# A change to a kernel

A Trainium2 kernel in Tile. Each change is traced through the code before it is run; then its result is given, and at the end why.

## The inputs

From the reference program:

~~~python
D_MODEL = 1024
BATCH = 1
SEQ = 512
DEPTH = 1
N_HEADS = 8
HEAD_DIM = 64
N_KV = 2
GQA = N_HEADS // N_KV
CMP_BLOCK = 32
CMP_STRIDE = 16
SLC_BLOCK = 64
N_SLC = 16
WINDOW = 512
Q_BLOCK = 128
SLC_Q_BLOCK = 64
FORCE_SCORE = 1e4
SCALE = 1.0 / math.sqrt(HEAD_DIM)
CONV_WIDTH = D_MODEL
CONV_K = 3
D_FF = 4 * D_MODEL
EPS = 1e-6
NEG_INF = -1e30
QW = N_HEADS * HEAD_DIM
KVW = N_KV * HEAD_DIM
SPLITS = (QW, KVW, KVW, KVW, KVW, KVW, KVW, 3 * N_HEADS,
          CONV_WIDTH, CONV_WIDTH, CONV_WIDTH, D_MODEL, D_MODEL)
PROJ_WIDTH = sum(SPLITS)
SPLIT_POINTS = tuple(int(v) for v in np.cumsum(SPLITS)[:-1])
kernel_name = "hybrid_nsa_shortconv_gated_block"
_drawn_inputs = setup_inputs
def setup_inputs(seed: int = 0) -> dict:
    key = jax.random.key(seed)
    ks = jax.random.split(key, 16)
    nrm = jax.random.normal
    L = DEPTH
    return {
        "x": nrm(ks[0], (BATCH, SEQ, D_MODEL), jnp.float32),
        "norm1_g": 1.0 + 0.1 * nrm(ks[1], (L, D_MODEL), jnp.float32),
        "w_in": nrm(ks[2], (L, D_MODEL, PROJ_WIDTH), jnp.float32) * D_MODEL ** -0.5,
        "q_norm_g": 1.0 + 0.1 * nrm(ks[3], (L, HEAD_DIM), jnp.float32),
        "k_norm_g": 1.0 + 0.1 * nrm(ks[4], (L, 3, HEAD_DIM), jnp.float32),
        "cmp_pos_k": 0.1 * nrm(ks[5], (L, CMP_BLOCK, HEAD_DIM), jnp.float32),
        "cmp_pos_v": 0.1 * nrm(ks[6], (L, CMP_BLOCK, HEAD_DIM), jnp.float32),
        "w_cmp_k": nrm(ks[7], (L, CMP_BLOCK * HEAD_DIM, HEAD_DIM), jnp.float32) * (CMP_BLOCK * HEAD_DIM) ** -0.5,
        "w_cmp_v": nrm(ks[8], (L, CMP_BLOCK * HEAD_DIM, HEAD_DIM), jnp.float32) * (CMP_BLOCK * HEAD_DIM) ** -0.5,
        "conv_w": nrm(ks[9], (L, CONV_K, CONV_WIDTH), jnp.float32) * CONV_K ** -0.5,
        "w_branch_a": nrm(ks[10], (L, QW, D_MODEL), jnp.float32) * QW ** -0.5,
        "w_branch_b": nrm(ks[11], (L, CONV_WIDTH, D_MODEL), jnp.float32) * CONV_WIDTH ** -0.5,
        "w_out": nrm(ks[12], (L, D_MODEL, D_MODEL), jnp.float32) * D_MODEL ** -0.5,
        "norm2_g": 1.0 + 0.1 * nrm(ks[13], (L, D_MODEL), jnp.float32),
        "w_up": nrm(ks[14], (L, D_MODEL, D_FF), jnp.float32) * D_MODEL ** -0.5,
        "w_down": nrm(ks[15], (L, D_FF, D_MODEL), jnp.float32) * D_FF ** -0.5,
    }
def setup_inputs(seed=0):
    import zlib
    import numpy as np
    out = dict(_drawn_inputs(seed))
    spreads = {}
    factors = {'q_norm_g': 3.747, 'k_norm_g': 4.887, 'cmp_pos_k': 8.0}
    for name, (base, spread) in spreads.items():
        noise = np.random.default_rng([zlib.crc32(name.encode()), seed]).standard_normal(out[name].shape)
        drawn = base * np.exp(spread * noise) if base else spread * noise
        out[name] = __import__('jax').numpy.asarray(drawn.astype(out[name].dtype))
    for name, factor in factors.items():
        out[name] = (out[name] * factor).astype(out[name].dtype)
    return out
~~~

## The kernel

This version passes the check below. Parts that the changes do not touch are left out, as marked.

~~~python
from contextlib import ExitStack
import concourse.bass as bass
import concourse.tile as tile
from concourse import mybir
F32 = mybir.dt.float32
F32R = mybir.dt.float32r
AF = mybir.ActivationFunctionType
ALU = mybir.AluOpType
AX = mybir.AxisListType
PSUM = bass.MemoryType.PSUM
P = 128
S = 512
DM = 1024
NH = 8
HD = 64
NT = S // P
NKO = DM // P
NFF = 4 * DM // P
EPS = 1e-6
NEG = -1.0e30
WMAX = 1024
Q0, KC0, VC0, KS0, VS0, KW0, VW0, G0 = 0, 512, 640, 768, 896, 1024, 1152, 1280
CB0, CC0, CX0, GA0, GB0 = 1304, 2328, 3352, 4376, 5400
C_POSK, C_POSV, C_GQ, C_GK, C_CW = 0, 16, 32, 33, 36
C_QS, C_SL, C_DD, C_DR, C_DC, C_MK, C_ID = 60, 68, 76, 588, 1100, 1228, 1356
C_G1 = C_ID + P
C_ALL = C_G1 + NKO
class Weights:
    def __init__(self, nc, raw, hl, flat, plan):
        self.nc, self.raw, self.hl, self.flat = nc, raw, hl, flat
        self.plan = plan
        self.at = 0
        self.loaded = {}
        self.parts = {}
        self.nl = 0
        self.wide = 1 << 30
        self.home = {}
        self.depth = 2
        self.step = 0
        self.ns = 0
    def dram(self, n):
        src = self.flat[self.at : self.at + P * n].rearrange("(p n) -> p n", p=P)
        self.at += P * n
        return src
    def load_to(self, i):
        while self.nl <= min(i, len(self.plan) - 1):
            e = self.plan[self.nl]
            n = e.shape[1]
            t = self.raw.tile([P, WMAX], F32, name="w_raw", tag="w_raw")
            for v in [slice(0, 512), slice(512, n)] if self.nl == 0 else [slice(0, n)]:
                self.nc.sync.dma_start(t[:, v], e[:, v])
            self.loaded[self.nl] = t[:, :n]
            self.nl += 1
    def split_step(self):
        nc, k = self.nc, self.ns
        if k >= len(self.plan):
            return
        if self.step == 0:
            self.load_to(k)
            pool = self.home.get(k, self.hl)
            hi = pool.tile([P, WMAX], F32R, name="w_hi", tag="w_hi")
            lo = pool.tile([P, WMAX], F32R, name="w_lo", tag="w_lo")
            self.parts[k] = (hi, lo)
        hi, lo = self.parts[k]
        t = self.loaded[k]
        n = t.shape[1]
        if k >= self.wide:
            v = slice(0, n)
        else:
            v = slice(0, n // 2) if self.step < 2 else slice(n // 2, n)
        if self.step % 2 == 0:
            nc.scalar.activation(hi[:, v], t[:, v], AF.Copy)
        else:
            nc.vector.tensor_tensor(lo[:, v], t[:, v], hi[:, v].bitcast(F32), ALU.subtract)
        self.step = (self.step + 1) % (2 if k >= self.wide else 4)
        if self.step == 0:
            self.loaded.pop(k)
            self.ns += 1
            self.load_to(self.ns + self.depth)
    def split_to(self, i):
        while self.ns <= min(i, len(self.plan) - 1):
            self.split_step()
    def get(self, i):
        self.split_to(i)
        return self.parts[i]
def layer(tc, flat, sizes, x, cst, wck, wcv, g2, out):
    nc = tc.nc
    top = ExitStack()
    def pool(name, bufs=1, psum=False, side=None, dram=False):
        kw = dict(name=name, bufs=bufs, reuse_waits="tile")
        if psum:
            kw["space"] = PSUM
        if dram:
            kw["space"] = bass.MemoryType.DRAM
        if side:
            kw["side"] = side
        es = ExitStack()
        p = es.enter_context(tc.tile_pool(**kw))
        return p, es.close
# ... lines 100 to 104 left out
    qkv, close_qkv = pool("qkv")
    sp, close_sp = pool("sp", side="right")
    pre, close_pre = pool("pre")
    ps_t, close_ps_t = pool("ps_t", 2, psum=True, side="left")
    ps_tr, close_ps_tr = pool("ps_tr", 2, psum=True, side="left")
    ps_acc, close_ps_acc = pool("ps_acc0", 4, psum=True, side="left")
    W = Weights(nc, wraw, whl, flat, [])
    W.plan = [W.dram(n) for n in sizes]
    dr, close_dr = pool("dr", dram=True)
    sums = []
    W.wide = len(W.plan)
    for g in range(4):
        for what in ("u", "d"):
            b11, b12, b21, b22 = (W.dram(2048) for _ in range(4))
            t1, t2, t3, t4 = t = [
                dr.tile([P, 2048], F32, name=f"t{what}{k + 1}_{g}") for k in range(4)
            ]
            sums.append([[m[:, v : v + 1024] for m in (b11, b12, b22, b21, *t)]
                         for v in (0, 1024)])
            def half(c, *ms):
                return [m[:, c * 1024 : (c + 1) * 1024] for m in ms]
            if what == "d":
                for m in (b11, b21, t1, t2, b22, t3, t4):
                    W.plan += half(0, m) + half(1, m)
            elif g:
                for c in range(2):
                    W.plan += half(c, b11, t1, t2, b22, t3, b21, t4)
            else:
                W.plan += half(0, b11, b21) + half(1, b11, b21) + half(0, t1) + half(1, t1) + half(0, t2, b22, t3)
                W.plan += half(1, t2) + half(0, t4) + half(1, t3, b22, t4)
    xs = [sp.tile([P, DM], F32, name=f"x{c}") for c in range(NT)]
    busy = sp.tile([P, 256], mybir.dt.int32, name="busy")
    nc.gpsimd.iota(busy, [[17749, 256]], base=1065353216, channel_multiplier=7001)
    busy = busy.bitcast(F32)
    cs = qkv.tile([P, C_ID], F32, name="cs")
    q_ss = qkv.tile([P, NT, NH], F32, name="q_ss")
    k_ss = qkv.tile([P, NT, 4], F32, name="k_ss")
    gq8 = qkv.tile([P, NH], F32, name="gq8")
    cst_s = qkv.tile([P, NT, NH], F32, name="cst_s")
    nst = qkv.tile([P, 4, 2, NT], F32, name="nst")
    qkv.tile([P, 56], F32, name="even")
    ident_g1 = cp.tile([P, P + NKO], F32, name="ident_g1")
    ident, g1t = ident_g1[:, :P], ident_g1[:, P:]
    warm_eps = cp.tile([P, 2], F32, name="warm_eps")
    warm, eps = warm_eps[:, 0:1], warm_eps[:, 1:2]
    nc.vector.memset(warm, 1.0)
    nc.vector.memset(eps, EPS)
    nc.scalar.activation(warm, warm, AF.Sqrt)
    def load_x(c):
        nc.sync.dma_start(xs[c], x[c * P : (c + 1) * P, :])
    nc.sync.dma_start(xs[0][:, :512], x[0:P, :512])
    nc.scalar.dma_start(ident_g1, cst[:, C_ID:])
    W.load_to(1)
    load_x(1)
    nc.sync.dma_start(xs[0][:, 512:], x[0:P, 512:])
    W.load_to(3)
    wck_t = pre.tile([P, 16, HD], F32, name="wck_t")
    wcv_t = pre.tile([P, 16, HD], F32, name="wcv_t")
    junk = sp.tile([P, DM], F32, name="junk")
    tx = sp.tile([P, DM], F32, name="tx")
    st1 = cp.tile([P, NT], F32, name="st1")
    xh = xtp.tile([P, NKO, S], F32R, name="xh")
    xl = xtp.tile([P, NKO, S], F32R, name="xl")
    def rms_scale(dst, ss, n):
        nc.scalar.activation(dst, ss, AF.Sqrt, scale=1.0 / n, bias=eps[: dst.shape[0]])
        nc.vector.reciprocal(dst, dst)
    idle = ps_acc.tile([P, 512], F32, name="acc", tag="acc")
    for _ in range(3):
        nc.tensor.matmul(idle[:, :256], busy[:, :P], busy, start=True, stop=True)
    g1p = [ps_t.tile([P, 512], F32, name="g1p", tag="acc") for _ in range(2)]
    for ko in range(NKO):
        o = ko % 4 * P
        nc.tensor.transpose(
            g1p[ko // 4][:, o : o + P], g1t[:, ko : ko + 1].to_broadcast([P, P]), ident
        )
    def norm_half(c, b):
        v = slice(b * 512, b * 512 + 512)
        nc.vector.scalar_tensor_tensor(
            xs[c][:, v], xs[c][:, v], st1[:, c : c + 1], g1p[b], op0=ALU.mult, op1=ALU.mult
        )
    def square(c):
        nc.scalar.activation(junk, xs[c], AF.Square, accum_out=st1[:, c : c + 1])
    def scale_rows(c):
        for b in range(2):
            norm_half(c, b)
    first = [ps_acc.tile([P, 4, P], F32, name="acc", tag="acc") for _ in range(2)]
    def first_square(b, ss):
        v = slice(b * 512, b * 512 + 512)
        nc.scalar.activation(junk[:, v], xs[0][:, v], AF.Square, accum_out=ss)
    def first_rows(b):
        v = slice(b * 512, b * 512 + 512)
        nc.vector.tensor_tensor(xs[0][:, v], xs[0][:, v], g1p[b], ALU.mult)
        for k in range(4):
            ko = 4 * b + k
            nc.tensor.transpose(first[b][:, k, :], xs[0][:, ko * P : (ko + 1) * P], ident)
    def part(c, b, src):
        return xh[:, 4 * b : 4 * b + 4, c * P : (c + 1) * P], xl[:, 4 * b : 4 * b + 4, c * P : (c + 1) * P], src[b]
    def high(c, b, src):
        h, _, m = part(c, b, src)
        nc.scalar.activation(h, m, AF.Copy)
    def low(c, b, src):
        h, l, m = part(c, b, src)
        nc.vector.tensor_tensor(l, m, h.bitcast(F32), ALU.subtract)
    def parts(c, src):
        for b in range(2):
            high(c, b, src)
            low(c, b, src)
    def blocks(m):
        return [m[:, b * 512 : b * 512 + 512].rearrange("p (k t) -> p k t", t=P) for b in range(2)]
    def transposed(src):
        pts = []
        for b in range(2):
            pt = ps_tr.tile([P, 4, P], F32, name="ptr", tag="tr")
            for k in range(4):
                ko = 4 * b + k
                nc.tensor.transpose(pt[:, k, :], src[:, ko * P : (ko + 1) * P], ident)
            pts.append(pt)
        return pts
    def scale_blocks(c, dst, src):
        row = busy[:, c * P : (c + 1) * P].unsqueeze(1).to_broadcast([P, 4, P])
        for d, m in zip(dst, src):
            nc.vector.tensor_tensor(d, m, row, ALU.mult)
    def mm3(ps, a, b, start, stop, **kw):
        nc.tensor.matmul(ps, a[0], b[0], start=start, stop=False, **kw)
        nc.tensor.matmul(ps, a[0], b[1], start=False, stop=False, **kw)
        nc.tensor.matmul(ps, a[1], b[0], start=False, stop=stop, **kw)
    q_sb = pre.tile([P, NT, 512], F32, name="q_sb")
    sq = pre.tile([P, 512], F32, name="sq")
    first_square(0, st1[:, 0:1])
    first_rows(0)
    W.split_step()
    high(0, 0, first)
    W.split_step()
    low(0, 0, first)
    W.split_to(0)
    load_x(2)
    load_x(3)
    nc.sync.dma_start(cs, cst[:, :C_ID])
    nc.sync.dma_start(wck_t, wck.rearrange("p (l e) -> p l e", e=HD))
    nc.sync.dma_start(wcv_t, wcv.rearrange("p (l e) -> p l e", e=HD))
    W.split_step()
    W.split_step()
    for b in range(2):
        v = slice(b * 512, b * 512 + 512)
        nc.vector.tensor_tensor(tx[:, v], xs[1][:, v], g1p[b], ALU.mult)
    W.split_to(1)
    first_square(1, warm)
    nc.gpsimd.tensor_tensor(st1[:, 0:1], st1[:, 0:1], warm, ALU.add)
    def xpart(ko, c):
        t = slice(c * P, (c + 1) * P)
        return xh[:, ko, t], xl[:, ko, t]
    q_ps = {}
    def q_product(c, ko, order=((0, 0), (0, 1), (1, 0))):
        if c not in q_ps:
            q_ps[c] = ps_acc.tile([P, 512], F32, name="acc", tag="acc")
        hl = W.get(ko // 2)
        w = slice(ko % 2 * 512, ko % 2 * 512 + 512)
        x2 = xpart(ko, c)
        for i, j in order:
            nc.tensor.matmul(
                q_ps[c], x2[i], hl[j][:, w],
                start=ko == 0 and (i, j) == (0, 0), stop=ko == NKO - 1 and (i, j) == order[-1],
            )
    late = ((0, 0), (1, 0), (0, 1))
    def q_products(c, kp):
        for ko in (2 * kp, 2 * kp + 1):
            q_product(c, ko)
    def q_finish(c):
        ps = q_ps[c]
        r = 1.0 if c > 1 else st1[:, c : c + 1]
        nc.scalar.activation(q_sb[:, c, :], ps, AF.Copy, scale=r)
        nc.scalar.activation(sq, ps, AF.Square, scale=r)
        nc.vector.tensor_reduce(
            q_ss[:, c, :], sq.rearrange("p (h d) -> p h d", d=HD), AX.X, ALU.add
        )
    q_product(0, 0)
    q_product(0, 1, late)
    q_product(0, 2, late)
    q_product(0, 3, late[:2])
    second = transposed(tx)
    q_product(0, 3, late[2:])
    high(1, 0, second)
    low(1, 0, second)
    high(1, 1, second)
    q_products(1, 0)
    first_rows(1)
    W.split_to(2)
    high(0, 1, first)
    low(0, 1, first)
    low(1, 1, second)
    q_products(1, 1)
    W.split_to(3)
    q_products(0, 2)
    square(1)
    square(2)
    rms_scale(st1[:, 0:3], st1[:, 0:3], DM)
    scale_rows(2)
    for dst, src in zip(blocks(tx), second):
        nc.scalar.activation(dst, src, AF.Copy)
    q_products(1, 2)
    pt = ps_tr.tile([P, 4, P], F32, name="ptr", tag="tr")
    for c in range(2):
        nc.tensor.transpose(pt[:, c, :], st1[:, c : c + 1].to_broadcast([P, P]), ident)
    nc.scalar.activation(busy, pt[:, 0:2, :].rearrange("p c t -> p (c t)"), AF.Copy)
    scale_blocks(0, blocks(xs[0]), first)
    square(3)
    rms_scale(st1[:, 3:4], st1[:, 3:4], DM)
    q_products(0, 3)
    parts(2, transposed(xs[2]))
    scale_rows(3)
    q_finish(0)
    q_products(1, 3)
    q_finish(1)
    q_products(2, 0)
    parts(0, blocks(xs[0]))
    q_products(2, 1)
    parts(3, transposed(xs[3]))
    scale_blocks(1, blocks(tx), blocks(tx))
    parts(1, blocks(tx))
    for c, kp in ((2, 2), (2, 3), (3, 0), (3, 1), (3, 2), (3, 3)):
        q_products(c, kp)
        if c == 3 and kp < 3:
            W.split_to(4 + kp)
        if kp == 3:
            q_finish(c)
    rms_scale(q_ss, q_ss, HD)
    for c in range(NT):
        v = q_sb[:, c, :].rearrange("p (h d) -> p h d", d=HD)
        (nc.gpsimd if c % 2 else nc.vector).tensor_tensor(
            v, v, q_ss[:, c, :].unsqueeze(2).to_broadcast([P, NH, HD]), ALU.mult
        )
    close_sp()
    W.depth = 4
    zp, close_zp = pool("zp", side="right")
    cvp, close_cvp = pool("cvp", 2, side="right")
    def sums_late(u):
        for (k, m), (k2, m2) in zip(((4, 0), (6, 1), (5, 2), (7, 3)), ((4, 1), (6, 2), (5, 4), (7, 5))):
            for h in u:
                nc.scalar.dma_start(h[k], h[m])
                nc.gpsimd.dma_start(h[k2], h[m2], accum_op=ALU.add)
                yield
    def sums_by_dma(sets):
        for u in sets:
            for k, m in ((4, 0), (6, 1), (5, 2), (7, 3)):
                for h in u:
                    nc.sync.dma_start(h[k], h[m])
                    yield
            for k, m in ((4, 1), (6, 2), (5, 4), (7, 5)):
                for h in u:
                    nc.gpsimd.dma_start(h[k], h[m], accum_op=ALU.add)
                    yield
    def sums_by_dve(sets, bufs):
        jobs = [h for u in sets for h in u] + [None]
        move = nc.sync.dma_start
        def add(a, b):
            nc.vector.tensor_tensor(a, a, b, ALU.add)
# ... lines 361 to 376 left out
    def background(steps, pace):
        for _ in bg[0]:
            pass
        bg[:] = steps, pace, 0.0
    def tick(us):
        bg[2] += us
        while bg[2] >= bg[1]:
            bg[2] -= bg[1]
            next(bg[0], None)
# ... lines 386 to 389 left out
    def later(k, fn):
        due.append((pos[0] + k, fn))
    def slot(us=None):
        pos[0] += 1
        tick(each[0] if us is None else us)
        for d in [d for d in due if d[0] <= pos[0]]:
            due.remove(d)
            d[1]()
        if items and items[0][0] <= pos[0]:
            items.pop(0)[1]()
    def drain():
        while items or due:
            slot(0)
    def tile_t(ci, rhs, nko, psp, tag="acc"):
        ps = psp.tile([P, S], F32, name="acc", tag=tag)
        tile_t_into(ps, ci, rhs, nko)
        return ps
    def tile_t_into(ps, ci, rhs, nko, n0=0, n1=S, ahead=2):
        hi, lo = W.get(ci)
        for ko in range(nko):
            w = slice(ko * P, (ko + 1) * P)
            mm3(
                ps[:, n0:n1],
# ... lines 413 to 417 left out
            if W.ns <= ci + ahead and ko % 2 == 0:
                W.split_step()
            slot()
        W.split_to(ci + ahead)
    KAB = {}
    for nm in ("ka", "kb", "va", "vb"):
        KAB[nm] = pre.tile([P, 8, 2, 32], F32, name=nm)
        if nm[1] == "b":
            nc.gpsimd.memset(KAB[nm][:, :, :, 31:32], 0.0)
    def cmp_rows(ps, nm, cpos):
        k = 0
        for half, ab in enumerate("ab"):
            dst = KAB[nm + ab]
            n = 32 - half
            for g in range(2):
                for par in range(2):
                    o = slice(par * HD, (par + 1) * HD)
                    src = ps[g * HD : (g + 1) * HD, :].rearrange(
                        "d (c l two) -> d two l c", two=2, l=8
# ... lines 437 to 446 left out
    kn = pre.tile([P, NT, 4, 2, HD], F32, name="kn")
    gates = cp.tile([P, NT, 24], F32, name="gates")
    V = qkv.tile([P, NT, 4, 2, HD], F32R, name="V")
    KS1 = [qkv.tile([P, 2 * S], F32R, name=f"KS1_{i}") for i in range(2)]
    KS2 = [qkv.tile([P, 2 * S], F32R, name=f"KS2_{i}") for i in range(2)]
    QS = [qkv.tile([P, S], F32R, name=f"QS_{h}") for h in range(NH)]
    nc.vector.tensor_scalar(
        gq8, cs[:, C_QS : C_QS + NH], cs[:, C_GQ : C_GQ + 1], None, op0=ALU.mult
    )
    def q_item(hp):
        pt = ps_tr.tile([P, 4, P], F32, name="ptr", tag="tr")
        for c in range(NT):
            nc.tensor.transpose(pt[:, c, :], q_sb[:, c, hp * P : (hp + 1) * P], ident)
        flat_pt = pt.rearrange("p c t -> p (c t)")
        both = []
        for e in range(2):
            h = 2 * hp + e
            a, b = slice(e * HD, (e + 1) * HD), slice((1 - e) * HD, (2 - e) * HD)
            both.append((h, a, b, gq8[a, h : h + 1]))
        for h, a, _, sc in both:
            nc.scalar.activation(QS[h][a, :], flat_pt[a, :], AF.Copy, scale=sc)
        for h, a, b, sc in both:
            nc.vector.scalar_tensor_tensor(
                QS[h][b, :], flat_pt[a, :], sc, QS[h][a, :].bitcast(F32),
                op0=ALU.mult, op1=ALU.subtract,
            )
    def k_item(i):
        br, g = i // 2, i % 2
        pt = ps_tr.tile([P, 4, P], F32, name="ptr", tag="tr")
        for c in range(NT):
            nc.tensor.transpose(
                pt[:, c if br else NT - 1 - c, :],
                kn[:, c, i, :, :].rearrange("p a d -> p (a d)"),
                ident,
            )
        flat_pt = pt.rearrange("p c t -> p (c t)")
# ... lines 483 to 485 left out
        nc.vector.scalar_tensor_tensor(
            k2, flat_pt, sc, k1.bitcast(F32), op0=ALU.mult, op1=ALU.subtract
        )
    kcn = pre.tile([64, 2, HD], F32, name="kcn")
    vcn = pre.tile([64, 2, HD], F32R, name="vcn")
    kc_ss = pre.tile([64, 1], F32, name="kc_ss")
    KC = qkv.tile([P, 2, 2, 32], F32R, name="KC")
    VC = qkv.tile([P, 2, 2, HD], F32R, name="VC")
    nc.gpsimd.memset(VC.bitcast(F32), 0.0)
    def compress(ps, nm, w):
        for l in range(16):
            src = KAB[nm + "ab"[l // 8]][:, l % 8, :, :].rearrange("p g c -> p (g c)")
            nc.tensor.matmul(ps, src, w[:, l, :], start=(l == 0), stop=(l == 15))
    def cmp_k():
        ps = ps_tr.tile([P, S], F32, name="ptr", tag="tr")
        compress(ps[:64, :HD], "k", wck_t)
        nc.scalar.activation(kcn[:, 0, :], ps[:64, :HD], AF.Square, accum_out=kc_ss)
        rms_scale(kc_ss, kc_ss, HD)
        for a in range(2):
            nc.vector.tensor_scalar(kcn[:, a, :], ps[:64, :HD], kc_ss, None, op0=ALU.mult)
    def cmp_v():
        ps = ps_tr.tile([P, S], F32, name="ptr", tag="tr")
        compress(ps[:64, :HD], "v", wcv_t)
        nc.scalar.activation(vcn[:, 0, :], ps[:64, :HD], AF.Copy)
        nc.vector.tensor_tensor(
            vcn[:, 1, :], ps[:64, :HD], vcn[:, 0, :].bitcast(F32), ALU.subtract
        )
        for g in range(2):
            src = vcn[32 * g : 32 * g + 32, :, :].bitcast(F32)
            nc.scalar.activation(VC[32 * g : 32 * g + 32, g, :, :], src, AF.Copy)
            nc.vector.tensor_copy(VC[64 + 32 * g : 96 + 32 * g, g, 0, :], src[:, 0, :])
    def cmp_kt():
        pt = ps_tr.tile([P, 4, P], F32, name="ptr", tag="tr")
        nc.tensor.transpose(pt[:, 0, :64], kcn.rearrange("p a d -> p (a d)"), ident[:64, :64])
        sc = cs[:, C_GK : C_GK + 1]
        src = pt[:, 0, :64].rearrange("p (g c) -> p g c", g=2)
        nc.scalar.activation(KC[:, :, 0, :], src, AF.Copy, scale=sc)
        nc.vector.scalar_tensor_tensor(
            KC[:, :, 1, :], src, sc, KC[:, :, 0, :].bitcast(F32), op0=ALU.mult, op1=ALU.subtract
        )
    def kv_gemm(ci):
        acc = [ps_acc.tile([P, 512], F32, name="acc", tag="acc") for _ in range(NT)]
        for kp in range(4):
            hi, lo = W.get(ci + kp)
            W.split_to(ci + kp + 2)
            for k in range(2):
                ko = 2 * kp + k
                w = slice(k * 268, (k + 1) * 268)
                for c in range(NT):
                    mm3(acc[c][:, :268], xpart(ko, c), (hi[:, w], lo[:, w]), ko == 0, ko == NKO - 1)
                slot(1.45)
        return acc
# ... lines 538 to 544 left out
    for c in range(NT):
        kraw = acc[c][:, :256].rearrange("p (b d) -> p b d", d=HD)
        nc.scalar.activation(sq[:, :256], acc[c][:, :256], AF.Square)
        nc.scalar.activation(kn[:, c, :, 0, :], kraw, AF.Copy)
        nc.scalar.activation(gates[:, c, 0:12], acc[c][:, 256:268], AF.Copy)
# ... lines 550 to 553 left out
    for c in range(NT):
        r = k_ss[:, c, :].unsqueeze(2).to_broadcast([P, 4, HD])
        nc.vector.tensor_tensor(kn[:, c, :, 1, :], kn[:, c, :, 0, :], r, ALU.mult)
        nc.gpsimd.tensor_tensor(kn[:, c, :, 0, :], kn[:, c, :, 0, :], r, ALU.mult)
    ps = tile_t(ci, (xh, xl), NKO, ps_t)
    ci += 1
# ... lines 560 to 581 left out
    pcs = [ap.tile([P, NH, 32], F32, name=f"pc{c}") for c in range(NT)]
    pct = [ap.tile([P, S], F32R, name=f"pct{r}") for r in range(4)]
    pbuf = [
        [ap.tile([P, P * (c + 1)], F32, name=f"p{b}_{c}") for c in range(1, NT)] for b in range(2)
    ]
    p0buf = [ap.tile([P, P], F32, name=f"pz{b}") for b in range(4)]
    def p_of(u, c):
        return pbuf[u % 2][c - 1] if c else p0buf[u % 4]
    ptb = [[ap.tile([P, 1408], F32R, name=f"pt{b}{i}") for i in range(2)] for b in range(2)]
    for t in ptb[0] + ptb[1]:
        nc.gpsimd.memset(t[:, 0:P].bitcast(F32), 0.0)
    nc.scalar.activation(gates, gates, AF.Exp, scale=-1.0)
    nc.vector.tensor_scalar(gates, gates, 1.0, None, op0=ALU.add)
    def cmp_scores(c):
        t = slice(c * P, (c + 1) * P)
        ps = ps_sc.tile([P, NH, 2, 32], F32, name="scc", tag="sc")
        for h in range(NH):
            g = h // 4
            nc.tensor.matmul(
                ps[:, 2 * (h % 4) + g, :, :], QS[h][:, t], KC[:, g, :, :].rearrange("p a c -> p (a c)"),
                start=True, stop=True,
# ... lines 603 to 611 left out
        nc.vector.tensor_reduce(s, pc, AX.X, ALU.max)
        nc.gpsimd.tensor_tensor(pc, pc, sb, ALU.subtract)
        nc.gpsimd.tensor_tensor(pc, pc, sl, ALU.mult)
        def second():
            nc.scalar.activation(pc, pc, AF.Exp)
            nc.gpsimd.tensor_tensor(pc, pc, mk, ALU.mult)
        def third():
            nc.vector.tensor_reduce(s, pc, AX.X, ALU.add)
            s_ = s.rearrange("p (r g) -> p r g", g=2)
            gt = gates[:, c, 0:NH].rearrange("p (g r) -> p r g", g=2)
            nc.vector.scalar_tensor_tensor(s_, s_, 1.0e-30, gt, op0=ALU.max, op1=ALU.mult)
            nc.vector.reciprocal(s, s)
            nc.gpsimd.tensor_tensor(pc, pc, sb, ALU.mult)
        later(3, second)
        later(6, third)
    def cmp_pt(k):
        pt = ps_tr.tile([P, 4, P], F32, name="ptr", tag="tr")
        for c in range(NT):
            nc.tensor.transpose(
                pt[:, c, :],
                pcs[c][:, 4 * k : 4 * k + 4, :].rearrange("p r c -> p (r c)"),
                ident,
            )
        flat_pt = pt.rearrange("p c t -> p (c t)")
        both = [(flat_pt[64 * i : 64 * i + 64], pct[2 * k + i]) for i in range(2)]
        for src, to in both:
            nc.scalar.activation(to[:64], src, AF.Copy)
        for src, to in both:
            nc.vector.tensor_tensor(to[64:], src, to[:64].bitcast(F32), ALU.subtract)
    units = [(h, br) for h in range(NH) for br in range(2)]
    oT = zp.tile([P, 4, S], F32, name="oT")
    pv_now = [None]
    def u_scores(u, c):
        h, br = units[u]
        n = P * (c + 1)
        a, b = (S - n, S + P) if c == 0 else (S, S + n) if br else (S - n, S)
        t = slice(c * P, (c + 1) * P)
        ps = ps_sc.tile([P, S], F32, name="sc", tag="sc")
        for k, ks in enumerate((KS1, KS2)):
            nc.tensor.matmul(
                ps[:, : b - a], QS[h][:, t], ks[h // 4][:, a:b], start=k == 0, stop=k == 1
            )
        def soft(v, src):
            p = p_of(v, c)
            mn, sm = (nst[:, v % 4, k, c : c + 1] for k in range(2))
            dd = C_DD + S - n if c == 0 or units[v][1] else C_DR
            nc.vector.tensor_tensor_reduce(
                p, src, cs[:, dd : dd + n], -(2.0 ** -(h + 1)), 3.0e38,
                op0=ALU.add, op1=ALU.min, accum_out=mn,
            )
            later(1, lambda: nc.scalar.activation(
                p, p, AF.Exp, scale=-1.0, bias=mn, accum_out=sm
            ))
        if c == 0:
            for k in range(2):
                soft(u + k, ps[:, k * P : (k + 1) * P])
        else:
            soft(u, ps[:, :n])
        def norm(c0):
            r = nst[:, u % 4, 1, c0 : c0 + 2]
            nc.vector.scalar_tensor_tensor(
                r, r, 1.0e-30, gates[:, c0 : c0 + 2, (br + 1) * NH + h], op0=ALU.max, op1=ALU.mult
            )
            nc.vector.reciprocal(r, r)
            for k in (c0 + 1, c0):
                nc.gpsimd.tensor_scalar(
                    p_of(u, k), p_of(u, k), nst[:, u % 4, 1, k : k + 1], 1.0,
                    op0=ALU.mult, op1=ALU.mult,
                )
        if c == 2 or c == br:
            later(3, lambda: norm(2 if c == 2 else 0))
    PT_AT = {3: 128, 2: 256, 1: 512, 0: 896}
    def u_trans(u, grp):
        br = units[u][1]
        pth, ptl = ptb[u % 2]
        pt = ps_tr.tile([P, S], F32, name="ptu", tag="tr")
        n = 0
        for j in grp:
            for c in range(j, NT):
                k = j if br else c - j
                nc.tensor.transpose(
                    pt[:, n : n + P], p_of(u, c)[:, k * P : (k + 1) * P], ident
                )
                n += P
        at = slice(PT_AT[grp[0]], PT_AT[grp[0]] + n)
        nc.scalar.activation(pth[:, at], pt[:, :n], AF.Copy)
        later(1, lambda: nc.vector.tensor_tensor(
            ptl[:, at], pt[:, :n], pth[:, at].bitcast(F32), ALU.subtract
        ))
    def u_pv(u, js):
# ... lines 702 to 704 left out
        if br == 0 and js[0] == 0:
            pv_now[0] = ps_pv.tile([P, S], F32, name="pv", tag="pv")
        pv = pv_now[0]
        for j in js:
            at, q0 = (0, 256) if j == 3 else (PT_AT[j], j * P)
            w = S - q0
            v = V[:, j, br * 2 + g, :, :].rearrange("p a d -> p (a d)")
            nc.tensor.matmul(
                pv[:, q0:], v, pth[:, at : at + w], start=(br == 0 and j == 0), stop=False
            )
            nc.tensor.matmul(
                pv[:HD, q0:], v[:, :HD], ptl[:, at : at + w], start=False, stop=False
            )
    def u_fin(u):
        h = units[u][0]
        g, r = h // 4, h % 4
        pv = pv_now[0]
        v = VC[:, g, :, :].rearrange("p a d -> p (a d)")
        nc.tensor.matmul(pv, v, pct[r], start=False, stop=True)
        o = oT[(h % 2) * HD : (h % 2 + 1) * HD, h // 2, :]
        nc.scalar.activation(o, pv[HD:, :], AF.Copy)
        nc.vector.tensor_tensor(o, pv[:HD, :], o, ALU.add)
    nu = len(units)
    seq, ends = [], []
    CMP_AT = [(0, 1), (0, 3), (1, 3), (2, 3)]
    for u in range(nu + 2):
        s = [lambda c=c, u=u: u_scores(u, c) for c in (3, 2, 1, 0)[: 4 - u % 2]] if u < nu else []
        t, f = [], []
        if 1 <= u <= nu:
# ... lines 734 to 749 left out
    def together(fs):
        return lambda: [f() for f in fs]
# ... lines 752 to 758 left out
    z = zp.tile([P, NKO, S], F32, name="z")
    us = [cvp.tile([P, S + 2], F32, name=f"u{b}", bufs=1) for b in range(2)]
    for u in us:
        nc.gpsimd.memset(u[:, 0:2], 0.0)
    for j in range(NKO):
        u = us[j % 2]
        cw = [cs[:, C_CW + 3 * j + k : C_CW + 3 * j + k + 1] for k in range(3)]
        y = cvp.tile([P, S], F32, name="y", tag="y", bufs=1)
# ... lines 767 to 769 left out
        def conv_u(u=u, y=y, ps=ps_x, cw=cw):
            nc.vector.tensor_tensor(u[:, 2:], ps, y, ALU.mult)
            nc.gpsimd.tensor_scalar(y, u[:, 2:], cw[2], 1.0, op0=ALU.mult, op1=ALU.mult)
        def conv_y(k, u=u, y=y, cw=cw):
            nc.vector.scalar_tensor_tensor(
                y, u[:, k : k + S], cw[k], y, op0=ALU.mult, op1=ALU.add
            )
        later(1, conv_u)
        later(4, lambda f=conv_y: f(1))
        later(6, lambda f=conv_y: f(0))
        ps_b = tile_t(ci + 2, (xh, xl), NKO, ps_t)
        later(1, lambda j=j, y=y, ps=ps_b: nc.vector.tensor_tensor(z[:, j, :], ps, y, ALU.mult))
        ci += 3
    drain()
# ... lines 784 to 787 left out
    zh = bp.tile([P, NKO, S], F32R, name="zh")
    zl = bp.tile([P, NKO, S], F32R, name="zl")
    oh = bp.tile([P, 4, S], F32R, name="oh")
    ol = bp.tile([P, 4, S], F32R, name="ol")
    mp, close_mp = pool("mp", side="right")
    mh = mp.tile([P, NKO, S], F32R, name="mh")
    ml = mp.tile([P, NKO, S], F32R, name="ml")
    mp.tile([P, 88], F32, name="even")
    bgp, close_bgp = pool("bgp", side="right")
    gp, close_gp = pool("gp", 2)
    def split(hi, lo, src):
        nc.scalar.activation(hi, src, AF.Copy)
        nc.vector.tensor_tensor(lo, src, hi.bitcast(F32), ALU.subtract)
    for n in range(NKO):
        sg = []
        for i in range(2):
            ps = tile_t(ci, (xh, xl), NKO, ps_t)
            s = gp.tile([P, S], F32, name=f"sg{i}", tag=f"sg{i}")
# ... lines 806 to 814 left out
        ps = tile_t(ci, (oh, ol), 4, ps_t)
        nc.vector.tensor_tensor(sg[0], ps, sg[0], ALU.mult)
        ps = tile_t(ci + 1, (zh, zl), NKO, ps_t)
        nc.vector.tensor_tensor(sg[1], ps, sg[1], ALU.mult)
        nc.vector.tensor_tensor(sg[0], sg[0], sg[1], ALU.add)
        split(mh[:, n, :], ml[:, n, :], sg[0])
        ci += 2
        if n == 0:
            r = [t[:, k : k + 2, :].rearrange("p a t -> p (a t)") for t, k in
                 ((z, 0), (z, 2), (z, 4), (z, 6), (oT, 0), (oT, 2))]
            r += [bgp.tile([P, 1024], F32, name=f"bg{k}") for k in range(2)]
# ... lines 826 to 829 left out
    NP = 4
    hp_, close_hp = pool("hp")
    hp_.tile([P, 8], F32, name="apart")
    hA = [hp_.tile([P, 3, 4, 256], F32R, name=f"hA{i}") for i in range(2)]
    hp_.tile([P, 120], F32, name="even")
    x1 = [hp_.tile([P, DM], F32, name=f"x1_{c}") for c in range(NT)]
    np_, close_np = pool("np")
    ht = np_.tile([P, 4, 4, 256], F32, name="ht")
    g2b = np_.tile([P, DM], F32, name="g2b")
    hn = [np_.tile([P, DM], F32, name=f"hn{b}") for b in range(2)]
    wo, close_wo = pool("wo", 2)
    W.home = {ci + 6: wo, ci + 7: wo}
    st2 = cp.tile([P, NT, 2], F32, name="st2")
# ... lines 843 to 846 left out
    def part(t, ko, c):
        s = slice(c * P, (c + 1) * P)
        return t[0][:, ko, s], t[1][:, ko, s]
    def res_add(c, nh, ps, o=0, n=512):
        v = x1[c][:, nh * 512 + o : nh * 512 + o + n]
        nc.vector.tensor_tensor(v, ps, v, ALU.add)
        return v
    def tok_gemm(ci, act, after, tok_outer, mid=None):
        if not tok_outer:
            acc = [ps_acc.tile([P, 512], F32, name="acc", tag="acc") for _ in range(NT)]
            for kp in range(4):
                hi, lo = W.get(ci + kp)
                W.split_to(ci + kp + 2)
                for k in range(2):
                    ko = 2 * kp + k
                    w = slice(k * 512, (k + 1) * 512)
                    tick(2.9)
                    for c in range(NT):
# ... lines 865 to 868 left out
        else:
            for c in range(NT):
                ps = ps_acc.tile([P, 512], F32, name="acc", tag="acc")
                for kp in range(4):
                    hi, lo = W.get(ci + kp)
                    for k in range(2):
                        ko = 2 * kp + k
                        w = slice(k * 512, (k + 1) * 512)
                        mm3(ps, part(act, ko, c), (hi[:, w], lo[:, w]), ko == 0, ko == NKO - 1)
                        if (c, ko) == (NT - 1, 6):
                            mid(c - 1)
                    tick(1.45)
                    if (c, kp) in ((2, 0), (2, 1), (3, 0)):
                        W.split_to(W.ns)
                after(c, ps)
                if 0 < c < NT - 1:
                    mid(c - 1)
    def o_first(c, ps):
        v = res_add(c, 0, ps)
        nc.scalar.activation(hn[c % 2][:, :512], v, AF.Square, accum_out=st2[:, c, 0:1])
    def o_second(c, ps):
        v = res_add(c, 1, ps)
        nc.scalar.activation(hn[c % 2][:, 512:], v, AF.Square, accum_out=st2[:, c, 1:2])
        if c == NT - 1:
            h_sum(S3, 0, 2, ALU.subtract, slice(0, P))
        r, r2 = st2[:, c, 0:1], st2[:, c, 1:2]
        nc.vector.tensor_scalar(r2, r2, 1.0 / DM, EPS, op0=ALU.mult, op1=ALU.add)
        nc.scalar.activation(r, r, AF.Sqrt, scale=1.0 / DM, bias=r2)
        nc.vector.reciprocal(r, r)
        nc.vector.scalar_tensor_tensor(hn[c % 2], x1[c], r, g2b, op0=ALU.mult, op1=ALU.mult)
    def h_chunk(c):
        th, o = c // 2, c % 2 * P
        o = slice(o, o + P)
        for kk in range(2):
            pt = ps_tr.tile([P, 4, P], F32, name="ptr", tag="tr")
            for k in range(4):
                ko = 4 * kk + k
                nc.tensor.transpose(pt[:, k, :], hn[c % 2][:, ko * P : (ko + 1) * P], ident)
            v = pt.rearrange("p (a h) t -> p h a t", h=2)
            a = slice(2 * kk, 2 * kk + 2)
            nc.scalar.activation(ht[:, 2 * th : 2 * th + 2, a, o], v, AF.Copy)
            if th:
                v, d = v[:, 1, :, :], [t[:, A22, a, o] for t in hA]
            else:
                d = [t[:, 0:2, a, o] for t in hA]
            nc.scalar.activation(d[0], v, AF.Copy)
            nc.vector.tensor_tensor(d[1], v, d[0].bitcast(F32), ALU.subtract)
    HT = {S2: 0, S4: 1, S3: 2, S1: 3}
    def h_sum(s_, i, j, op, o=slice(0, 256)):
        nc.vector.tensor_tensor(ht[:, HT[s_], :, o], ht[:, i, :, o], ht[:, j, :, o], op)
    def h_parts(s_, o=slice(0, 256)):
        hi, lo = (t[:, HT[s_], :, o] for t in hS)
        nc.scalar.activation(hi, ht[:, HT[s_], :, o], AF.Copy)
        nc.vector.tensor_tensor(lo, ht[:, HT[s_], :, o], hi.bitcast(F32), ALU.subtract)
    tok_gemm(ci, (mh, ml), o_first, False)
    def o_mid(c):
        h_chunk(c)
        if c == 2:
            h_sum(S1, 2, 3, ALU.subtract, slice(0, P))
    tok_gemm(ci + 4, (mh, ml), o_second, True, mid=o_mid)
    ci += 8
# ... lines 930 to 934 left out
    hS = [hs_.tile([P, 4, 4, 256], F32R, name=f"hS{i}") for i in range(2)]
    hs_.tile([P, 80], F32, name="even")
    gp2, close_gp2 = pool("gp2", side="right")
    def h_of(s_, kp):
        if s_ < S3:
            return [t[:, s_, kp, :] for t in hA]
        return [t[:, HT[s_], kp, :] for t in hS]
    act, close_up = [], None
    def open_act():
        nonlocal close_up
        close_np()
        up, close_up = pool("up")
        act.extend(up.tile([P, NP, 7, 256], F32R, name=f"u{i}") for i in "hl")
    class Quad:
        def __init__(self, q):
            self.q = q
            self.y, self.x = (
                ps_acc.tile([P, 2, 256], F32, name="uacc", tag="acc") for _ in range(2)
            )
            self.t = {}
        def mm(self, ps, s_, start):
            nonlocal ci
            hi, lo = W.get(ci)
            for r in range(2):
                for kp in range(4):
                    w = slice((4 * r + kp) * P, (4 * r + kp + 1) * P)
                    mm3(ps[:, r, :], (hi[:, w], lo[:, w]), h_of(s_, kp),
                        start and r == 0 and kp == 0, r == 1 and kp == 3, skip_group_check=True)
                    if W.ns <= ci + 3 and kp % 2 == 0:
                        W.split_step()
                    slot()
            W.split_to(ci + 3)
            ci += 1
        def keep(self, nm, ps):
            self.t[nm] = gp2.tile([P, 2, 256], F32, name=nm, tag=nm, bufs=1 + (nm == "p5"))
            nc.scalar.activation(self.t[nm], ps, AF.Copy)
        def dst(self, i, v):
            q = 2 * (self.q % 2)
            return act[i][:, q : q + 2, v, :]
        def square(self, d):
            if self.q < 2:
                nc.scalar.activation(d, d, AF.Relu)
                nc.scalar.activation(d, d, AF.Square)
                return
            nc.vector.scalar_tensor_tensor(d, d, 0.0, d, op0=ALU.max, op1=ALU.mult)
        def high(self, v, src):
            nc.scalar.activation(self.dst(0, v), src, AF.Copy)
        def low(self, v, src):
            nc.vector.tensor_tensor(
                self.dst(1, v), src, self.dst(0, v).bitcast(F32), ALU.subtract
            )
        def block(self, v, d, a, b, op, k=0, sq=2):
            nc.vector.tensor_tensor(d, a, b, op)
            later(sq, lambda: self.square(d))
            later(4 + k, lambda: self.high(v, d))
            later(6 + k, lambda: self.low(v, d))
        def p1(self):
            self.mm(self.y, A11, True)
            self.keep("p1", self.y)
        def p2(self, k=0, sq=2):
            self.mm(self.x, A12, True)
            self.a11 = gp2.tile([P, 2, 256], F32, name="a11", tag="a11", bufs=2)
            self.block(A11, self.a11, self.x, self.t["p1"], ALU.add, k, sq)
        def p5(self):
            self.z = ps_t.tile([P, 2, 256], F32, name="uz", tag="acc")
            self.mm(self.z, S1, True)
            self.keep("p5", self.z)
        def p6(self):
            self.mm(self.y, S2, False)
            self.keep("u2", self.y)
        def p3(self):
            self.mm(self.z, S4, False)
            self.G = gp2.tile([P, 2, 6, 256], F32, name="G", tag="G")
            k = 8 if self.q == 0 else 0
            self.block(A12, self.g(A12), self.z, self.t["u2"], ALU.subtract, k, 2 + k // 2)
        def p7(self):
            self.mm(self.y, S3, False)
            self.a22 = gp2.tile([P, 2, 256], F32, name="a22", tag="a22")
            self.block(A22, self.a22, self.t["p5"], self.y, ALU.subtract)
        def p4(self):
# ... lines 1015 to 1017 left out
            if self.q < 2:
                nc.scalar.activation(a21, a21, AF.Square)
            else:
                nc.vector.scalar_tensor_tensor(
                    a21, self.y, 0.0, a21, op0=ALU.max, op1=ALU.mult
                )
            def sum_(d, a, b, op):
                nc.vector.tensor_tensor(self.g(d), a, b, op)
            def parts(k, a, b=None):
                v = slice(a, (b or a) + 1)
                src = self.G[:, :, v.start - 1 : v.stop - 1, :]
                later(k, lambda: self.high(v, src))
                later(k + 2, lambda: self.low(v, src))
            later(1, lambda: sum_(S1, a21, self.a22, ALU.subtract))
# ... lines 1032 to 1047 left out
        def g(self, v):
            return self.G[:, :, v - 1, :]
# ... lines 1050 to 1079 left out
    def st_down(ci, last):
        def two(psp, tag):
            return [psp.tile([P, 512], F32, name="dacc", tag=tag) for _ in range(2)]
        each[0] = 0.68
        x, z, y = two(ps_acc, "acc"), two(ps_acc, "acc"), two(ps_tr, "tr")
        def add(c, nh, ps, op, done=False, o=0, n=512):
            v = x1[c][:, nh * 512 + o : nh * 512 + o + n]
            nc.vector.tensor_tensor(v, v, ps[:, o : o + n], op)
            if last and done:
                o += nh * 512
                nc.sync.dma_start(out[c * P : (c + 1) * P, o : o + n], v)
# ... lines 1091 to 1112 left out
            def after(j, o=0, n=512):
                for h, nh, op, done in reads:
                    add(h + j, nh, ps[j], op, done, o, n)
# ... lines 1116 to 1143 left out
    def add(m):
        k, n = m.shape
        out.append(np.ascontiguousarray(m.reshape(k // P, P, n).transpose(1, 0, 2)).reshape(P, -1))
    def cols(w, c0, n=P):
        return w[:, c0 : c0 + n]
# ... lines 1149 to 1196 left out
    return qs, sl, dd, dr, dc, mk, np.eye(P, dtype=f)
def kernel(**inputs):
# ... lines 1199 to 1205 left out
    def pos(m):
        return m.reshape(16, 2, HD).transpose(1, 2, 0).reshape(P, 16)
    def wc(m):
        return np.ascontiguousarray(m.reshape(16, P, HD).transpose(1, 0, 2)).reshape(P, 16 * HD)
    gq = np.tile(a["q_norm_g"][0], 2).reshape(P, 1)
    gk = np.tile(a["k_norm_g"][0].T, (2, 1))
# ... lines 1212 to 1225 left out
    t = {k: nc.dram_tensor(k, v.shape, F32, kind="ExternalInput").ap() for k, v in arrays.items()}
    out = nc.dram_tensor("y_out", (S, DM), F32, kind="ExternalOutput").ap()
# ... lines 1228 to 1232 left out
~~~

## The check

Each version is built for the chip and then run in the instruction-level simulator with its race detector on. The run must end, and the outputs must be finite and agree with the reference within bounds. A version can fail by a data race, a semaphore race, a deadlock, NaN or inf, wrong values, a read of memory that it has not written, or a refusal by the build. The simulator fills memory that was never written with NaN and refuses most reads of bytes that still belong to an earlier tile. Tile gives a tile its slot at its first write; tiles of one tag take their slots in the order in which the code first writes them, while other ready work may be reordered; a deadlock over slots is found when the kernel is built.

## Change 1, to the kernel above

~~~diff
--- before.py
+++ after.py
@@ -152,16 +152,21 @@
     nc.scalar.activation(warm, warm, AF.Sqrt)
     def load_x(c):
         nc.sync.dma_start(xs[c], x[c * P : (c + 1) * P, :])
-    nc.sync.dma_start(xs[0][:, :512], x[0:P, :512])
+    def load_half(c, b):
+        v = slice(b * 512, b * 512 + 512)
+        nc.sync.dma_start(xs[c][:, v], x[c * P : (c + 1) * P, v])
+    load_half(0, 0)
     nc.scalar.dma_start(ident_g1, cst[:, C_ID:])
+    load_half(1, 0)
     W.load_to(1)
-    load_x(1)
-    nc.sync.dma_start(xs[0][:, 512:], x[0:P, 512:])
+    load_half(0, 1)
+    load_half(1, 1)
     W.load_to(3)
     wck_t = pre.tile([P, 16, HD], F32, name="wck_t")
     wcv_t = pre.tile([P, 16, HD], F32, name="wcv_t")
     junk = sp.tile([P, DM], F32, name="junk")
     tx = sp.tile([P, DM], F32, name="tx")
+    st2 = sp.tile([P, 2], F32, name="st2")
     st1 = cp.tile([P, NT], F32, name="st1")
     xh = xtp.tile([P, NKO, S], F32R, name="xh")
     xl = xtp.tile([P, NKO, S], F32R, name="xl")
@@ -188,15 +193,18 @@
         for b in range(2):
             norm_half(c, b)
     first = [ps_acc.tile([P, 4, P], F32, name="acc", tag="acc") for _ in range(2)]
-    def first_square(b, ss):
+    second = [ps_tr.tile([P, 4, P], F32, name="ptr", tag="tr") for _ in range(2)]
+    raw = (first, second)
+    def half_square(c, b):
         v = slice(b * 512, b * 512 + 512)
-        nc.scalar.activation(junk[:, v], xs[0][:, v], AF.Square, accum_out=ss)
-    def first_rows(b):
+        nc.scalar.activation(junk[:, v], xs[c][:, v], AF.Square, accum_out=(st1, st2)[b][:, c : c + 1])
+    def half_scale(c, b):
         v = slice(b * 512, b * 512 + 512)
-        nc.vector.tensor_tensor(xs[0][:, v], xs[0][:, v], g1p[b], ALU.mult)
+        nc.vector.tensor_tensor((xs[0], tx)[c][:, v], xs[c][:, v], g1p[b], ALU.mult)
+    def half_turn(c, b):
         for k in range(4):
             ko = 4 * b + k
-            nc.tensor.transpose(first[b][:, k, :], xs[0][:, ko * P : (ko + 1) * P], ident)
+            nc.tensor.transpose(raw[c][b][:, k, :], (xs[0], tx)[c][:, ko * P : (ko + 1) * P], ident)
     def part(c, b, src):
         return xh[:, 4 * b : 4 * b + 4, c * P : (c + 1) * P], xl[:, 4 * b : 4 * b + 4, c * P : (c + 1) * P], src[b]
     def high(c, b, src):
@@ -230,26 +238,33 @@
         nc.tensor.matmul(ps, a[1], b[0], start=False, stop=stop, **kw)
     q_sb = pre.tile([P, NT, 512], F32, name="q_sb")
     sq = pre.tile([P, 512], F32, name="sq")
-    first_square(0, st1[:, 0:1])
-    first_rows(0)
+    for c in range(2):
+        half_square(c, 0)
+        half_scale(c, 0)
+        half_turn(c, 0)
     W.split_step()
     high(0, 0, first)
     W.split_step()
     low(0, 0, first)
+    high(1, 0, second)
+    low(1, 0, second)
     W.split_to(0)
     load_x(2)
     load_x(3)
     nc.sync.dma_start(cs, cst[:, :C_ID])
     nc.sync.dma_start(wck_t, wck.rearrange("p (l e) -> p l e", e=HD))
     nc.sync.dma_start(wcv_t, wcv.rearrange("p (l e) -> p l e", e=HD))
-    W.split_step()
-    W.split_step()
-    for b in range(2):
-        v = slice(b * 512, b * 512 + 512)
-        nc.vector.tensor_tensor(tx[:, v], xs[1][:, v], g1p[b], ALU.mult)
     W.split_to(1)
-    first_square(1, warm)
-    nc.gpsimd.tensor_tensor(st1[:, 0:1], st1[:, 0:1], warm, ALU.add)
+    for c in range(2):
+        half_square(c, 1)
+    nc.gpsimd.tensor_tensor(st1[:, 0:2], st1[:, 0:2], st2, ALU.add)
+    for c in range(2):
+        half_scale(c, 1)
+    W.split_to(2)
+    for c in range(2):
+        high(c, 1, raw[c])
+        low(c, 1, raw[c])
+    W.split_to(3)
     def xpart(ko, c):
         t = slice(c * P, (c + 1) * P)
         return xh[:, ko, t], xl[:, ko, t]
@@ -277,25 +292,18 @@
         nc.vector.tensor_reduce(
             q_ss[:, c, :], sq.rearrange("p (h d) -> p h d", d=HD), AX.X, ALU.add
         )
-    q_product(0, 0)
-    q_product(0, 1, late)
+    for ko in range(2):
+        order = ((0, 0), (0, 1), (1, 0)) if ko == 0 else late
+        for c in range(2):
+            q_product(c, ko, order[:2])
+        for c in range(2):
+            q_product(c, ko, order[2:])
     q_product(0, 2, late)
-    q_product(0, 3, late[:2])
-    second = transposed(tx)
-    q_product(0, 3, late[2:])
-    high(1, 0, second)
-    low(1, 0, second)
-    high(1, 1, second)
-    q_products(1, 0)
-    first_rows(1)
-    W.split_to(2)
-    high(0, 1, first)
-    low(0, 1, first)
-    low(1, 1, second)
+    q_product(0, 3, late)
+    for c in range(2):
+        half_turn(c, 1)
     q_products(1, 1)
-    W.split_to(3)
     q_products(0, 2)
-    square(1)
     square(2)
     rms_scale(st1[:, 0:3], st1[:, 0:3], DM)
     scale_rows(2)
~~~

### Trace

1. The diff, hunk by hunk.
   - Loads: `load_x(1)` becomes `load_half(1, 0)` and `load_half(1, 1)` on the sync queue. xs[0] keeps its two halves. `st2` [P, 2] F32 is added to `sp`.
   - Helpers: `second` is now two `ps_tr` tiles of tag "tr", named early. `raw = (first, second)`. `first_square` and `first_rows` become `half_square`, `half_scale` and `half_turn`.
   - Prologue: the b=0 work covers both chunks. The b=1 squares, the gpsimd sum and the scales follow, then `high(c, 1, raw[c])`, `low(c, 1, raw[c])` and `W.split_to(3)`.
   - Products: ko 0 and 1 are interleaved over c. `half_turn(c, 1)` sits after `q_product(0, 3, late)`. `transposed(tx)`, `q_products(1, 0)`, `first_rows(1)` and `square(1)` are gone.

2. Loads. `v` is 0:512 or 512:1024, and `x[c * P : (c + 1) * P, v]` has shape [128, 512], matching `xs[c][:, v]`. The four calls cover xs[0] and xs[1] completely. `half_square(1, 0)` reads xs[1][:, 0:512], which `load_half(1, 0)` writes, and Tile orders the read behind that DMA. Chunks 2 and 3 still come from `load_x(2)` and `load_x(3)`. This hunk closes.

3. Sums of squares. `(st1, st2)[b][:, c : c + 1]` gives st1[:,0], st1[:,1] for b=0 and st2[:,0], st2[:,1] for b=1. All four are written before `nc.gpsimd.tensor_tensor(st1[:, 0:2], st1[:, 0:2], st2, ALU.add)`. Its operands are all in SBUF, which GpSimd may use, and the shapes are [128, 2]. `square(2)` writes st1[:,2] before `rms_scale(st1[:, 0:3], ...)`. Removing `square(1)` loses nothing, because both halves of row block 1 are in the sum.

4. Is x destroyed before its square is read? For c=0, `half_scale(0, b)` overwrites xs[0][:, v] in place, but `half_square(0, b)` is written before it in both loops. For c=1 the result goes to `tx`, and xs[1] stays raw. The write-after-read on xs[0] is a tracked dependency. Closed.

5. First half of the transposes. `half_turn(c, 0)` runs k = 0..3 with ko = 0..3 and writes `raw[c][0][:, k, :]`. For c=0 that is first[0] from xs[0][:, 0:512]. For c=1 it is second[0] from tx[:, 0:512], which `half_scale(1, 0)` has just written. `high(0, 0, first)`, `low(0, 0, first)`, `high(1, 0, second)` and `low(1, 0, second)` follow. Thus xh and xl for ko 0..3 of chunks 0 and 1 have proper sources.

6. Second half. The writer of `first[1]` and `second[1]` must be found. `first = [ps_acc.tile(...) for _ in range(2)]` and `second = [ps_tr.tile(...) for _ in range(2)]` only name the tiles. The only statement that writes index b of either is in `half_turn`: `nc.tensor.transpose(raw[c][b][:, k, :], ...)`. With b=1 it is called only in `for c in range(2): half_turn(c, 1)`, after `q_product(0, 3, late)`.

7. Who reads them, and where in program order? After `W.split_to(2)` the code executes, for c=0, `high(0, 1, first)`. `part` returns `src[b]` = first[1], and `nc.scalar.activation(h, m, AF.Copy)` reads all [128, 4, 128] of it. `low(0, 1, first)` then reads first[1] on VectorE. For c=1, `high(1, 1, second)` and `low(1, 1, second)` read second[1]. All four come before `def xpart`, hence before any `q_product` call and before `half_turn(c, 1)`.

8. Could the calls be deferred, so that execution meets them in the other order? `high` and `low` issue `nc.scalar` and `nc.vector` instructions directly. No `later` or `slot` is involved here. Could the scheduler move the transposes ahead? Dependencies follow program order: the later write of first[1] is a write-after-read against `high(0, 1, first)`, so it is kept behind the read. Reordering cannot supply the data.

9. Could the bytes be legitimately filled by something else? Under their own names, no. Tile gives a slot at the first write, so first[1] and second[1] have none when they are read. The `ps_acc` tiles written before this point are `idle` and first[0]; the `ps_tr` tile written is second[0]. Whatever bank the read reached would be unwritten or would hold another tile's data. The removed code had `first_rows(1)` before `high(0, 1, first)` and `transposed(tx)` before `high(1, 1, second)`. Both orderings disappeared with this change.

10. Consumers. `q_products(0, 2)` takes ko = 4 and 5 from `xpart`, which reads xh and xl blocks made only from those premature copies. Nothing rewrites them before that product; `parts(0, blocks(xs[0]))` comes much later. The real transposes write first[1] and second[1], and only `scale_blocks(0, blocks(xs[0]), first)` and the copy of `second` into `tx` read them. Bad values would enter q_ps[0] and q_ps[1] if a run reached that far.

11. Products of ko 0 to 3. For c=0 and c=1, ko=0: `order[:2]` is (0,0),(0,1), with start on (0,0); then `order[2:]` is (1,0). For ko=1, `late` is split the same way. ko 2 and 3 of c=0 are whole, and `q_products(1, 1)` supplies ko 2 and 3 of c=1. Every term appears once, and the two accumulators are separate tiles of one bank each. Stop fires only at ko=7.

12. Slots. "acc" in `ps_acc` is first written in the order idle, first[0], q_ps[0], q_ps[1], first[1]; the fifth can follow idle, whose last use is the third warm-up matmul. q_ps[2] needs an earlier tile to finish, and first[0] and first[1] have their last read in `scale_blocks(0, ...)`, ahead of `q_products(2, 0)`. In `ps_tr`, `second` ends at its copy into `tx`, before `pt` is written. No cycle stands out apart from the unslotted reads. `st2` in `sp` adds 8 bytes a partition of data; the later `st2` in `cp` is a separate tile, used after `close_sp()`.

13. Weighing. The arithmetic, sums and product terms are sound. The certain fault, on every schedule, is that `high(0, 1, first)` reads first[1] before its only writer `half_turn(0, 1)`, and likewise for second[1]. It is met before any product of ko 4. The forecast is a refusal of a read of memory that was never written; NaN in q or a slot complaint would be secondary forms of the same fault.

Verdict before the run: it reads memory that it has not written, or goes out of bounds (chance of passing: 2 in 100).

### Result

The version read memory that it had not written, or went out of bounds.

~~~text
RuntimeError: Attempt to read data for psum tensor acc_176 (id: 5) accessed memory that's potentially conflicting with
  - acc_161 (line 176, 
~~~

## Trying a fix

Steps 6 and 7 found it: acc_176 is likely first[1], whose unslotted read meets acc_161, likely idle (line 176); the message is cut there. The copies must follow the transposes. Moving the copies, for first[1] and second[1] alike, keeps the planned products ahead of half_turn(c, 1).

~~~diff
--- before.py
+++ after.py
@@ -262,7 +262,4 @@
         half_scale(c, 1)
     W.split_to(2)
-    for c in range(2):
-        high(c, 1, raw[c])
-        low(c, 1, raw[c])
     W.split_to(3)
     def xpart(ko, c):
@@ -303,4 +300,6 @@
     for c in range(2):
         half_turn(c, 1)
+        high(c, 1, raw[c])
+        low(c, 1, raw[c])
     q_products(1, 1)
     q_products(0, 2)
~~~

Each b=1 tile is now transposed before its copies, and both precede the ko 4 products. The acc tiles are first written as idle, first[0], q_ps[0], q_ps[1], first[1], the order of the passing kernel. The two weight splits stay early, but all four weights are live together anyway. The 8 bytes of st2 and the unprinted pool sizes remain a small risk, so a pass is likely. Chance of passing: 90 in 100.

The patched version passed the check.

The run confirms the patched version as a whole, including the early weight splits and the added `st2`; it was not run on a chip. The patch cures the fault by program order, with no wait beyond those that Tile derives from it: all four copies follow the transposes that feed them. What it gives up is the change's early place for these copies, which now stand behind the products of ko 0 and 1 and those of ko 2 and 3 for chunk 0. No other printed place needs mending.

## Why change 1 failed

The rule comes from the check's text: a tile gets its slot at its first write, and most reads of bytes that still belong to an earlier tile are refused.

A chip would be harmed too (not run): the late transposes are kept behind the read, so `xh` and `xl` blocks 4 to 7 of chunks 0 and 1 take old PSUM contents. `q_products` for ko 4 to 7 of both chunks use them before `parts(0, blocks(xs[0]))` and `parts(1, blocks(tx))` rewrite them.

The trace in hindsight. The forecast was right, and steps 6 and 7 decided it. Step 8 rightly shut out rescue by reordering, and step 9 foresaw a bank that "would be unwritten or would hold another tile's data"; the message bears out the second, with `idle` as the likely other tile. Step 13 worded the forecast as memory "never written", with the slot complaint as a secondary form, while step 9 had kept both open. Its NaN form did not come first. Step 12's slot order, with `first[1]` following `idle`, holds for the patched version, where the run met no deadlock.

To carry over. When a change names tiles early, in PSUM or SBUF, or moves their writes or reads, find for each list index the first statement that writes it, and check that it stands before the first read of that same index.
